# A change to a kernel

A Trainium2 kernel in Tile for eight cores. Each change is traced through the code before it is run; then its result is given, and at the end why.

## The inputs

From the reference program:

~~~python
D_MODEL = 1024
BATCH = 1
SEQ = 1024
DEPTH = 1
CTX_LEN = 256
GRID_W = 64
D_MIX = D_MODEL
RET_HEADS = 4
RET_DK = 64
RET_DV = 128
D_RET_QK = RET_HEADS * RET_DK
D_RET_V = RET_HEADS * RET_DV
FOURIER_GROUPS = 4
FOURIER_CH = 128
D_FOURIER = FOURIER_GROUPS * FOURIER_CH
D_IN = 2 * D_RET_QK + 3 * D_RET_V + D_FOURIER
D_FF = 2816
RET_CHUNK = 128
ROPE_BASE = 10000.0
N_MOD = 9
EPS = 1e-6
kernel_name = "hybrid_retention_fourier_macaron_dit_block"
_drawn_inputs = setup_float32
def setup_float32(seed: int = 0) -> dict:
    key = jax.random.key(0)
    ks = jax.random.split(key, 18)
    f32 = jnp.float32
    nrm = lambda k, shape, s: (jax.random.normal(k, shape, f32) * s)
    gain = lambda k, shape: 1.0 + 0.02 * jax.random.normal(k, shape, f32)
    base_decay = jnp.log(1.0 - 2.0 ** (-5.0 - jnp.arange(RET_HEADS, dtype=f32)))
    ret_log_decay = base_decay[None, None, :] * (1.0 + 0.05 * jax.random.normal(ks[11], (DEPTH, 2, RET_HEADS), f32))
    return {
        "x": nrm(ks[0], (BATCH, SEQ, D_MODEL), 1.0),
        "c": nrm(ks[1], (BATCH, D_MODEL), 1.0),
        "ctx": nrm(ks[2], (BATCH, CTX_LEN, D_MODEL), 1.0),
        "c_ctx": nrm(ks[3], (D_MODEL,), 1.0),
        "w_mod": nrm(ks[4], (DEPTH, D_MODEL, N_MOD * D_MODEL), 0.5 * D_MODEL ** -0.5),
        "b_mod": nrm(ks[5], (DEPTH, N_MOD * D_MODEL), 0.02),
        "norm_ffn1": gain(ks[6], (DEPTH, D_MODEL)),
        "w13_ffn1": nrm(ks[7], (DEPTH, D_MODEL, 2 * D_FF), D_MODEL ** -0.5),
        "w2_ffn1": nrm(ks[8], (DEPTH, D_FF, D_MODEL), D_FF ** -0.5),
        "norm_mix": gain(ks[9], (DEPTH, D_MODEL)),
        "w_in": nrm(ks[10], (DEPTH, D_MODEL, D_IN), D_MODEL ** -0.5),
        "ret_log_decay": ret_log_decay,
        "w_out": nrm(ks[12], (DEPTH, D_MIX, D_MODEL), D_MIX ** -0.5),
        "norm_ffn2": gain(ks[13], (DEPTH, D_MODEL)),
        "w13_ffn2": nrm(ks[14], (DEPTH, D_MODEL, 2 * D_FF), D_MODEL ** -0.5),
        "w2_ffn2": nrm(ks[15], (DEPTH, D_FF, D_MODEL), D_FF ** -0.5),
        "norm_final": gain(ks[16], (D_MODEL,)),
    }
def setup_float32(seed=0):
    import zlib
    import numpy as np
    out = dict(_drawn_inputs(seed))
    spreads = {}
    factors = {'norm_ffn1': 8.0, 'norm_mix': 32.967, 'norm_ffn2': 22.326, 'norm_final': 8.366}
    for name, (base, spread) in spreads.items():
        noise = np.random.default_rng([zlib.crc32(name.encode()), seed]).standard_normal(out[name].shape)
        drawn = base * np.exp(spread * noise) if base else spread * noise
        out[name] = __import__('jax').numpy.asarray(drawn.astype(out[name].dtype))
    for name, factor in factors.items():
        out[name] = (out[name] * factor).astype(out[name].dtype)
    return out
def setup_inputs():
    return {k: jnp.asarray(v).astype(jnp.bfloat16) for k, v in setup_float32(0).items()}
~~~

## The kernel

This version passes the check below. Parts that the changes do not touch are left out, as marked.

~~~python
from contextlib import ExitStack
import numpy as np
from concourse import mybir, bass
from concourse.libnrt import logical_to_physical_core_id, get_dma_mask_from_physical, PhysicalAddress
ALL = [list(range(8))]
BF = mybir.dt.bfloat16
F32 = mybir.dt.float32
ACT = mybir.ActivationFunctionType
OP = mybir.AluOpType
EPS = 1e-6
NJ = 11
def input_shard_spec():
    return {}
def _np_bf16(a):
    import ml_dtypes
    return np.asarray(a, dtype=np.float32).astype(ml_dtypes.bfloat16)
KC_D, KC_L, KC_XI, KC_Z, KC_ZC, KC_F0, KC_F1 = 0, 128, 256, 384, 385, 393, 394
KC_P0, KC_P1, KC_Q0, KC_Q1, KC_OH, KC_ROPE, KC_N = 395, 396, 397, 398, 399, 407, 407 + 192
def _core_consts():
    out = np.zeros((8, 128, KC_N), np.float32)
    m = np.arange(128)[:, None]
    c = np.arange(128)[None, :]
    inv = 10000.0 ** (-np.arange(16, dtype=np.float32) / 16)
    for r in range(8):
        p = r % 2
        d = (c - m) if p == 0 else (m - c)
        out[r, :, KC_D:KC_D + 128] = np.maximum(d, 0)
        out[r, :, KC_L:KC_L + 128] = 0.125 * (d >= 0)
        out[r, :, KC_XI:KC_XI + 128] = (c + 1) if p == 0 else (128 - c)
        out[r, :, KC_Z] = (127 - np.arange(128)) if p == 0 else np.arange(128)
        mm = 32 * np.arange(8)[None, :] + np.arange(32)[:, None]
        out[r, 0:32, KC_ZC:KC_ZC + 8] = (255 - mm) if p == 0 else mm
        f0, f1 = float(p == 0), float(p == 1)
        out[r, :, KC_F0], out[r, :, KC_F1] = f0, f1
# ... lines 35 to 38 left out
        t = 128 * r + np.arange(128)
        ang = np.concatenate([(t // 64)[:, None] * inv, (t % 64)[:, None] * inv], axis=-1)
        cs, sn = np.cos(ang), np.sin(ang)
        out[r, :, KC_ROPE:KC_ROPE + 64] = np.concatenate([cs, cs], axis=-1)
        out[r, :, KC_ROPE + 64:KC_ROPE + 128] = np.concatenate([-sn, sn], axis=-1)
    return out.reshape(1024, KC_N)
def _dft_tables():
    n = np.arange(1024)
    th = 2 * np.pi * ((n[:, None] * n[None, :]) % 1024) / 1024
    c, s = np.cos(th) / 32, np.sin(th) / 32
    tab = np.stack([c.reshape(1024, 2, 512), s.reshape(1024, 2, 512)], axis=0)
    return _np_bf16(tab.transpose(2, 0, 1, 3).reshape(4 * 1024, 512))
# ... lines 51 to 64 left out
SYNC = mybir.DependencyInfo(mybir.DependencyClass.Sync, mybir.DependencyReason.DATA)
def kernel(tc, ins, outs):
    with ExitStack() as ctx:
        _body(ctx, tc, ins, outs)
def _body(ctx, tc, ins, outs):
# ... lines 70 to 78 left out
    def pace(inst, depth=2):
        if len(paced) >= depth:
            after(inst, paced[-depth])
        paced.append(inst)
        return inst
    def after(inst, *gates):
        for g in gates:
            tc.add_manual_dep(inst.ins, g.ins.name, SYNC, reason="pace")
    with tc.manual_schedule(), tc.sbuf_pool(name="sb", bufs=1) as sb, tc.sbuf_pool(name="wk", bufs=2) as wk, \
            tc.psum_pool(name="psA", bufs=2) as psA, tc.psum_pool(name="psB", bufs=4) as psB:
        def T(shape, dt, name, tag=None):
            return sb.tile(shape, dt, name=name, tag=tag or name)
        def L(shape, dt, name, tag=None):
            return late.tile(shape, dt, name=name, tag=tag or name)
        def PA(shape, dt, name):
            return psA.tile(shape, dt, name=name, tag="A")
        def PB(shape, dt, name):
            return psB.tile(shape, dt, name=name, tag="B")
        def dummy_act(func):
            nc.scalar.activation(dumm[:], epst[:], func)
        def warm(ps, n, last=512):
            for i in range(n):
                w = 512 if i < n - 1 else last
                nc.tensor.matmul(ps[:, 0:w], ident, cht[:, 0:w], start=True, stop=True)
        epst = T([128, 1], F32, "epst")
        nc.vector.memset(epst[:], EPS)
# ... lines 105 to 111 left out
        rA = T([64, 8, 256], BF, "rA")
        rB = T([128, 8, 192], BF, "rB")
        rX = T([32, 8, 192], BF, "rX")
        rC = T([128, 8, 128], BF, "rC")
# ... lines 116 to 120 left out
        vec = early.tile([16, 128], BF, name="vec")
        vn1 = early.tile([8, 128], BF, name="vn1")
        vn = early.tile([24, 128], BF, name="vn")
        bm = early.tile([72, 128], BF, name="bm")
# ... lines 125 to 128 left out
        nc.scalar.dma_start(out=cht[:], in_=ch_d[:, :])
        chG, chT, ident, ones = (cht[:, i * 128:(i + 1) * 128] for i in range(4))
        dummy_act(ACT.Silu)
        nc.scalar.activation(vec[:], vec[:], ACT.Silu)
        dummy_act(ACT.Sqrt)
        nc.gpsimd.dma_start(out=vn1[:], in_=row(ins["norm_ffn1"][0]))
        nc.gpsimd.dma_start(out=bm[:], in_=row(ins["b_mod"][0]))
        xo = early.tile([128, 1024], BF, name="xo")
        xp = early.tile([128, 1024], BF, name="xp")
        xc = early.tile([64, 1024], BF, name="xc")
        nc.sync.dma_start(out=xo[:], in_=ins["x"][0, bass.ds(pid * 128, 128), :])
        nc.sync.dma_start(out=xp[:], in_=ins["x"][0, bass.ds(mate * 128, 128), :])
        nc.sync.dma_start(out=xc[0:32, :], in_=ins["ctx"][0, bass.ds(pid * 32, 32), :])
        nc.sync.dma_start(out=xc[32:64, :], in_=ins["ctx"][0, bass.ds(mate * 32, 32), :])
        wm1 = early.tile([128, 8, 256], BF, name="wm1")
        wmv = ins["w_mod"][0].rearrange("(k p) n -> p k n", p=128)
        nc.sync.dma_start(out=wm1[:], in_=wmv[:, :, bass.ds(pid * 256, 256)])
        def new_w13():
            return [T([128, 8, 2, 256 if i < 5 else 128], BF, f"w13_{i}", f"w13_{i}") for i in range(6)]
        def new_w2():
            return [T([128, 2 if i < 5 else 1, 1024], BF, f"w2_{i}", f"w2_{i}") for i in range(6)]
        w13t, w2t = new_w13(), new_w2()
        def load_w13(name, i, w13t):
            v = ins[name][0].rearrange("(k p) n -> p k n", p=128)
            n = 256 if i < 5 else 128
            return [nc.sync.dma_start(out=w13t[i][:, :, ab, :],
                                      in_=v[:, :, bass.ds(par * 1408 + ab * 2816 + i * 256, n)])
                    for ab in range(2)]
        def load_w2(name, i, w2t):
            n = 2 if i < 5 else 1
            v = ins[name][0][bass.ds(par * 1408 + i * 256, 128 * n), :]
            return nc.sync.dma_start(out=w2t[i][:], in_=v.rearrange("(j p) d -> p j d", p=128))
        wm2 = early.tile([128, 8, 896], BF, name="wm2")
# ... lines 162 to 182 left out
        win_tags = {0: "w13_0", 1: "w13_1", 4: "w13_2", 2: "win_d0", 3: "win_d1"}
        wint = {}
        wiv = ins["w_in"][0].rearrange("(k p) n -> p k n", p=128)
        def load_win(i, *gates, ks=(0, 1)):
            if ks[0] == 0:
                wint[i] = T([128, 8, 512], BF, f"win_{i}", win_tags[i])
            for hk in ks:
                after(pace(nc.sync.dma_start(out=wint[i][:, 4 * hk:4 * hk + 4, :],
                                             in_=wiv[:, 4 * hk:4 * hk + 4, i * 512:(i + 1) * 512])), *gates)
        wo = T([128, 8, 1024], BF, "wo")
        wov = ins["w_out"][0].rearrange("(k p) n -> p k n", p=128)
        def load_wo(q, gate):
            after(pace(nc.sync.dma_start(out=wo[:, 2 * q:2 * q + 2, :], in_=wov[:, 2 * q:2 * q + 2, :])), gate)
        late_stack = ctx.enter_context(ExitStack())
        shared = [t[:] for t in (all1, all2, *rsA, *rsB, rA, rB, rX, rC, rY, rF, xcat)]
        with tc.collective(replica_groups=ALL, shared_outs=shared, sems=16) as cc:
            sems = list(cc.sems)
            nsem = [0]
            def bcast(cc, sems, dst, src, **kw):
                s = nsem[0]
                nsem[0] += 1
                inc = cc.remote_dma_broadcast_einops(dst, src, remote_sem=sems[s], **kw)
                cc.wait_inc(sems[s], inc, acquire=[dst])
            def a2a(dst, src):
                bcast(cc, sems, dst[:], src[:], rearrange="R p S f -> S p R f")
            def pair_send(cc, sems, dst, src):
                s = nsem[0]
                nsem[0] += 1
                for arm in tc.SwitchCoreId([mybir.EngineType.Pool], n=128):
                    r = arm.logical % 8
                    peer = logical_to_physical_core_id(arm.logical - r + (r ^ 1), 0, trn_type="TRN2")
                    pa = PhysicalAddress.from_phys(peer)
                    mask = get_dma_mask_from_physical(arm.pa.phys, peer)
                    cc.remote_dma(dst, src, remote_sem=sems[s], pid=pa.pnc, routing_id=pa.rid,
                                  dma_engine_mask=mask)
                cc.wait_inc(sems[s], 16, acquire=[dst])
            ssq = T([128, 3], F32, "ssq")
            nc.vector.memset(ssq[:], 1.0)
            h = T([128, 8, 160], F32, "h")
            vT_ps = PB([128, 16], BF, "vT_ps")
            nc.tensor.transpose(vT_ps[:], vec[:], ident[0:16, 0:16])
            condT = T([128, 2, 8], BF, "condT")
            nc.vector.tensor_copy(condT[:], vT_ps[:].rearrange("p (s k) -> p s k", s=2))
            junk = early.tile([128, 1024], BF, name="junk")
            junk2 = early.tile([128, 1024], BF, name="junk2")
            nc.scalar.activation(junk[:], xo[:], ACT.Square, accum_out=ssq[:, 0:1])
            nc.vector.scalar_tensor_tensor(junk2[:], xp[:], 1.0, xp[:], op0=OP.mult, op1=OP.mult, accum_out=ssq[:, 1:2])
            xraw = [PB([128, 4, 160], BF, "xraw") for _ in range(2)]
            for k in range(8):
                nc.tensor.transpose(xraw[k // 4][:, k % 4, 32:160], xo[:, k * 128:(k + 1) * 128], ident)
            nc.scalar.activation(junk[0:64, :], xc[:], ACT.Square, accum_out=ssq[0:64, 2:3])
            for k in range(8):
                nc.tensor.transpose(xraw[k // 4][:, k % 4, 0:32], xc[0:32, k * 128:(k + 1) * 128], ident[0:32, 0:32])
            nc.scalar.activation(ssq[:], ssq[:], ACT.Sqrt, bias=epst[:], scale=1.0 / 1024)
            nc.vector.reciprocal(ssq[:], ssq[:])
            xr = [early.tile([128 if i < 2 else 64, 1024], BF, name=f"xr{i}") for i in range(3)]
            nc.vector.tensor_scalar(xr[0][:], xo[:], ssq[:, 0:1], None, op0=OP.mult)
            nc.vector.tensor_scalar(xr[1][:], xp[:], ssq[:, 1:2], None, op0=OP.mult)
            bT_ps = PB([128, 80], BF, "bT_ps")
            nc.tensor.transpose(bT_ps[:, 0:72], bm[:], ident[0:72, 0:72])
            nc.tensor.transpose(bT_ps[:, 72:80], vn1[:], ident[0:8, 0:8])
            ab0 = PA([128, 2, 512], F32, "ab")
            warm(ab0[:, 0, :], 4)
            m1_ps = PB([128, 2, 2], F32, "m1_ps")
            for b in range(2):
                for k in range(8):
                    nc.tensor.matmul(m1_ps[:, b, :], wm1[:, k, b * 128:(b + 1) * 128], condT[:, :, k],
                                     start=(k == 0), stop=(k == 7))
            dummy_act(ACT.Silu)
            mine1 = T([128, 4], F32, "mine1")
            mine1_i = nc.vector.tensor_copy(mine1[:], m1_ps[:].rearrange("p a b -> p (a b)"))
            after(w13_k[2], mine1_i)
            bcast(cc, sems, all1[:], mine1[:], repeat="R p f -> S p R f")
            nc.vector.tensor_scalar(xr[2][:], xc[:], ssq[0:64, 2:3], None, op0=OP.mult)
            xT = PA([128, 2, 8, 128], BF, "xT")
            xTc = PB([128, 8, 64], BF, "xTc")
            for i, dst in ((0, xT[:, 0]), (1, xT[:, 1]), (2, xTc)):
                for k in range(8):
                    n = 64 if i == 2 else 128
                    nc.tensor.transpose(dst[:, k, :], xr[i][:, k * 128:(k + 1) * 128], ident[0:n, 0:n])
            bT = T([128, 72], F32, "bT")
            nc.vector.tensor_copy(bT[:], bT_ps[:, 0:72])
            gT = T([128, 4, 8], F32, "gT")
            nc.vector.tensor_copy(gT[:, 0, :], bT_ps[:, 72:80])
            MT = T([128, 9, 8, 2], F32, "MT")
            mview = MT[:].rearrange("p j k s -> p (j k) s")
# ... lines 269 to 271 left out
            def scale_table(i, j):
                nc.vector.scalar_tensor_tensor(At[:, i], MT[:, j], 1.0,
                                               gT[:, i, :].unsqueeze(2).to_broadcast([128, 8, 2]),
                                               op0=OP.add, op1=OP.mult)
            scale_table(0, 1)
            xm = early.tile([128, 8, 2, 160], BF, name="xm")
            for k in range(8):
                am, bmm = At[:, 0, k, 0:1], MT[:, 0, k, 0:1]
                ac, bc = At[:, 0, k, 1:2], MT[:, 0, k, 1:2]
                nc.vector.tensor_scalar(xm[:, k, :, 32:160], xT[:, :, k, :], am, bmm, op0=OP.mult, op1=OP.add)
                nc.scalar.activation(xm[:, k, :, 0:32], xTc[:, k, :].rearrange("p (a b) -> p a b", a=2), ACT.Identity,
                                     bias=bc, scale=ac)
            hT = T([128, NJ, 320], BF, "hT")
            def mods2():
                m2_ps = PB([128, 7, 2], F32, "m2_ps")
                for b in range(7):
                    for k in range(8):
                        nc.tensor.matmul(m2_ps[:, b, :], wm2[:, k, b * 128:(b + 1) * 128], condT[:, :, k],
                                         start=(k == 0), stop=(k == 7))
                mine2 = T([128, 14], F32, "mine2")
                nc.vector.tensor_copy(mine2[:], m2_ps[:].rearrange("p a b -> p (a b)"))
                bcast(cc, sems, all2[:], mine2[:], repeat="R p f -> S p R f")
            for j in range(NJ):
                ab = PA([128, 2, 512], F32, "ab") if j else ab0
                wt = w13t[j // 2]
                order = [(s, k) for k in range(8) for s in range(2)] if j == 0 else [(s, k) for s in range(2) for k in range(8)]
                for s, k in order:
                    nc.tensor.matmul(ab[:, s, 0:320], wt[:, k, s, (j % 2) * 128:(j % 2) * 128 + 128],
                                     xm[:, k, :, :], start=(k == 0), stop=(k == 7))
                if j == 0:
                    for half in range(2):
                        nc.vector.tensor_copy(h[:, half * 4:half * 4 + 4, :], xraw[half][:])
                sl = wk.tile([128, 320], F32, name="sl", tag="sl")
                nc.scalar.activation(sl[:, 0:320], ab[:, 0, 0:320], ACT.Silu)
                nc.vector.tensor_tensor(hT[:, j, 0:320], sl[:, 0:320], ab[:, 1, 0:320], op=OP.mult)
                if j == 7:
                    mods2()
                    vT2 = PB([128, 24], BF, "vT2")
                    nc.tensor.transpose(vT2[:], vn[:], ident[0:24, 0:24])
                    nc.vector.tensor_copy(gT[:, 1:4, :], vT2[:].rearrange("p (s k) -> p s k", s=3))
                if j == 5:
                    for i in (0, 1, 4):
                        load_win(i)
            nc.vector.tensor_tensor(mview[:, 16:72, :], all2[:].rearrange("p r (b s) -> p (r b) s", s=2),
                                    bT[:, 16:72].unsqueeze(2).to_broadcast([128, 56, 2]), op=OP.add)
            scale_table(1, 4)
            scale_table(2, 7)
            gates = T([128, 2, 8, 2], F32, "gates")
            nc.vector.tensor_scalar(gates[:, 0], MT[:, 2], 0.5, None, op0=OP.mult)
            nc.vector.tensor_scalar(gates[:, 1], MT[:, 8], 0.5, None, op0=OP.mult)
            lgf = T([128, 8], F32, "lgf")
            lg = T([128, 1], F32, "lg")
            nc.vector.tensor_tensor(lgf[:], lgall[:], kc[:, KC_OH:KC_OH + 8], op=OP.mult)
# ... lines 325 to 335 left out
            xi_t = T([64, 128], F32, "xi_t")
            zeta = T([128, 2], F32, "zeta")
            zetac = T([32, 8], F32, "zetac")
            nc.vector.tensor_copy(xi_t[:], dec_all[0:64, 128:256])
            for i in range(2):
                nc.vector.tensor_scalar(zeta[:, i:i + 1], dec_all[:, 256:257], 0.125, fl[i], op0=OP.mult, op1=OP.mult)
            nc.vector.tensor_scalar(zetac[:], dec_all[0:32, 257:265], 0.125, None, op0=OP.mult)
            early_cm.__exit__(None, None, None)
            late = late_stack.enter_context(tc.sbuf_pool(name="late", bufs=1, reuse_waits="tile"))
            class Norm:
                def __init__(self, name, pool, sq, lo, n):
                    self.n, self.sq, self.lo = n, sq, lo
                    self.nm = pool([128, 512], F32, "nm")
                    self.rt = T([128, 1], F32, f"rt_{name}")
                    self.rb = self.nm[:, 256:256 + n]
                def sums(self):
                    n = self.n
                    for d in range(8):
                        nc.tensor.matmul(self.nm[0:n, 0:1], self.sq[:, d, self.lo:self.lo + n], ones[:, 0:1],
                                         start=(d == 0), stop=(d == 7))
                    nc.scalar.activation(self.rt[0:n], self.nm[0:n, 0:1], ACT.Sqrt, bias=epst[0:n], scale=1.0 / 1024)
                def root(self):
                    n = self.n
                    nc.vector.reciprocal(self.rt[0:n], self.rt[0:n])
                    self.dg = wk.tile([128, 128], F32, name="dg", tag="dg")
                    nc.vector.tensor_scalar(self.dg[0:n, 0:n], ident[0:n, 0:n], self.rt[0:n], None, op0=OP.mult)
                def rows(self):
                    n = self.n
                    nc.tensor.matmul(self.rb, onesf[0:n, :], self.dg[0:n, 0:n], start=True, stop=True)
                def scaled(self, lo, q):
                    n = self.n
                    tn = wk.tile([128, 4, 96], F32, name="tn", tag="tn")
                    nc.vector.tensor_tensor(tn[:, :, 0:n], h[:, 4 * q:4 * q + 4, lo:lo + n],
                                            self.rb.unsqueeze(1).to_broadcast([128, 4, n]), op=OP.mult)
                    return tn
                def modulate(self, dst, lo, ai, bi, segs, qs=(0, 1)):
                    for q in qs:
                        tn = self.scaled(lo, q)
                        for dd in range(4):
                            d = 4 * q + dd
                            for (a, b, s) in segs:
                                sc_, bi_ = At[:, ai, d, s:s + 1], MT[:, bi, d, s:s + 1]
                                if (dd + s) % 2 == 1:
                                    nc.scalar.activation(dst(d, a, b), tn[:, dd, a:b], ACT.Identity, bias=bi_, scale=sc_)
                                else:
                                    self.final = nc.vector.tensor_scalar(dst(d, a, b), tn[:, dd, a:b], sc_, bi_, op0=OP.mult, op1=OP.add)
            class Down:
                def __init__(self, cc, sems, w2t, mov, n, lo, segs, gate, sq, recv, snd):
                    self.__dict__.update(locals())
                    self.per = 8 // len(recv)
                    self.held = ()
                def step(self, d):
                    n, lo, per = self.n, self.lo, self.per
                    y = PB([128, 512], F32, "y")
                    for j in range(NJ):
                        nc.tensor.matmul(y[:, 0:2 * n], self.w2t[j // 2][:, j % 2, d * 128:(d + 1) * 128],
                                         self.mov(j), start=(j == 0), stop=(j == NJ - 1))
                    c, o_ = d // per, d % per
                    for (a, b, s) in self.segs:
                        self.last = nc.scalar.activation(self.snd[c][:, o_, a:b], y[:, n + a:n + b], ACT.Copy, scale=self.gate[:, d, s:s + 1])
                    if o_ == per - 1 and c not in self.held:
                        pair_send(self.cc, self.sems, self.recv[c][:], self.snd[c][:])
# ... lines 398 to 400 left out
                def join(self, c):
                    r = slice(c * self.per, (c + 1) * self.per)
                    hv = h[:, r, self.lo:self.lo + self.n]
                    nc.vector.tensor_tensor(hv, self.recv[c][:], hv, op=OP.add)
                    nc.scalar.activation(self.sq[:, r, 0:self.n], hv, ACT.Square)
# ... lines 406 to 409 left out
            hT3 = hT[:].rearrange("p j (i c) -> p j i c", i=2)
            xn = T([128, 8, 160], BF, "xn")
            segsA, segsB = ((0, 32, 1), (32, 96, 0)), ((0, 64, 0),)
            dA = Down(cc, sems, w2t, lambda j: hT3[:, j, :, 0:96], 96, 0, segsA, gates[:, 0], sqA, rsA, sndA)
            dB = Down(cc, sems, w2t, lambda j: hT3[:, j, :, 96:160], 64, 96, segsB, gates[:, 0], sqB, rsB, sndB)
            xnA = lambda d, a, b: xn[:, d, a:b]
            for d in range(8):
                dA.step(d)
                if d == 3:
                    dummy_act(ACT.Sqrt)
            for d in range(8):
                dB.step(d)
                if d == 0:
                    dA.join(0)
                if d == 3:
                    dA.join(1)
                    nA = Norm("A", PA, sqA, 0, 96)
                if d == 5:
                    dB.join(0)
                if d == 6:
                    nA.sums()
                    nA.root()
            nA.rows()
            ckp = PB([128, 512], F32, "ckp")
            warm(ckp[:], 4)
            nA.modulate(xnA, 0, 1, 3, segsA, (0,))
            dB.join(1)
            dB.join(2)
            load_win(2, dB.last)
            for q in range(2):
                load_wo(q, dB.last)
            load_win(3, dB.last, ks=(0,))
            dft = [T([128, 8, 512], BF, f"dft_{i}", f"w13_{3 + i}") for i in range(2)]
            sA = L([64, 8, 256], BF, "sA")
            sB = L([128, 8, 192], BF, "sB")
            sX = L([32, 8, 192], BF, "sX")
            sC = L([128, 8, 128], BF, "sC")
            G = L([128, 8, 128], BF, "G")
            dup = lambda ap, n: ap.unsqueeze(2).to_broadcast([ap.shape[0], 4, 2, n])
            sh = lambda ap: ap.rearrange("p (h t) f -> p h t f", t=2)
            cvp = PB([128, 512], F32, "cvp")
            cvp2 = PB([128, 512], F32, "kps")
            def ctx_proj(ps, w, lo, ks):
                for k in ks:
                    nc.tensor.matmul(ps[0:32, 0:512 - lo], xn[:, k, 0:32], wint[w][:, k, lo:512], start=(k == 0), stop=(k == 7))
            uT = PA([128, 4, 128], F32, "uT")
            def u_proj(g, lo):
                for k in range(8):
                    nc.tensor.matmul(uT[:, g, lo:lo + 64], wint[4][:, k, g * 128:(g + 1) * 128],
                                     xn[:, k, 32 + lo:96 + lo], start=(k == 0), stop=(k == 7))
            ctx_proj(ckp, 0, 256, range(0, 4))
            dB.join(3)
            nB = Norm("B", PB, sqB, 0, 64)
            nB.sums()
            ctx_proj(cvp, 1, 0, range(0, 3))
            warm(cvp2[:], 2)
            nA.modulate(xnA, 0, 1, 3, segsA, (1,))
            nB.root()
# ... lines 468 to 470 left out
            for g in range(4):
                u_proj(g, 0)
            nB.modulate(lambda d, a, b: xn[:, d, 96 + a:96 + b], 96, 1, 3, segsB)
            for t in range(2):
                nc.scalar.activation(sh(sX[:, :, 0:64])[:, :, t, :], ckp[0:32, 0:256].rearrange("p (h f) -> p h f", h=4), ACT.Copy)
            for t in range(2):
                nc.scalar.activation(sh(sX[:, :, 64:192])[:, :, t, :], cvp[0:32, :].rearrange("p (h f) -> p h f", h=4), ACT.Copy)
            a2a(rX, sX)
            kps = cvp2[:, 0:256]
            for k in range(8):
                nc.tensor.matmul(kps, xn[:, k, 32:160], wint[0][:, k, 256:512], start=(k == 0), stop=(k == 7))
            vps = [PB([128, 256], F32, "vps") for _ in range(2)]
            for i in range(2):
                for k in range(8):
                    nc.tensor.matmul(vps[i][:], xn[:, k, 32:160], wint[1][:, k, 256 * i:256 * i + 256], start=(k == 0), stop=(k == 7))
            qps = PA([128, 256], F32, "qps")
            for k in range(8):
                nc.tensor.matmul(qps[:], xn[:, k, 32:160], wint[0][:, k, 0:256], start=(k == 0), stop=(k == 7))
            def load_dft(cs, hk, gate):
                after(pace(nc.sync.dma_start(out=dft[cs][:, 4 * hk:4 * hk + 4, :],
                                             in_=dft_d[bass.ds(par * 2048 + cs * 1024 + hk * 512, 512), :]
                                             .rearrange("(k p) n -> p k n", p=128))), gate)
            rc = L([128, 8, 64], F32, "rc")
            rsn = L([128, 8, 2, 32], F32, "rsn")
            qkr = L([128, 8, 64], BF, "qkr")
            for half, ps in ((1, kps), (0, qps[:])):
                hs = slice(4 * half, 4 * half + 4)
                ps4 = ps.rearrange("p (h t d) -> p h t d", h=4, t=2)
                cosb = kc[:, KC_ROPE:KC_ROPE + 64].unsqueeze(1).to_broadcast([128, 4, 64])
                rot_i = nc.vector.tensor_tensor(rc[:, hs, :], ps.rearrange("p (h d) -> p h d", h=4), cosb, op=OP.mult)
                for t in range(2):
                    sb_ = kc[:, KC_ROPE + 64 + 32 * t:KC_ROPE + 96 + 32 * t].unsqueeze(1).to_broadcast([128, 4, 32])
                    nc.vector.tensor_tensor(rsn[:, hs, t, :], ps4[:, :, 1 - t, :], sb_, op=OP.mult)
                nc.vector.tensor_tensor(qkr[:, hs, :], rc[:, hs, :], rsn[:, hs].rearrange("p h t d -> p h (t d)"), op=OP.add)
                if half:
                    load_dft(0, 0, rot_i)
                else:
                    load_dft(0, 1, rot_i)
                    nc.gpsimd.tensor_copy(sh(sB[:, :, 0:64]), dup(qkr[:, 4:8, :], 64))
                    kzx = L([32, 8, 64], BF, "kzx")
                    nc.vector.tensor_tensor(kzx[:], rX[:, :, 0:64], zetac[:].unsqueeze(2).to_broadcast([32, 8, 64]), op=OP.mult)
            for i in range(2):
                for t in range(2):
                    nc.scalar.activation(sh(sB[:, :, 64:192])[:, 2 * i:2 * i + 2, t, :],
                                         vps[i][:].rearrange("p (h f) -> p h f", h=2), ACT.Copy)
            a2a(rB, sB)
            qkT = [PB([64, 4, 128], BF, "qkT") for _ in range(2)]
            for i in range(4):
                nc.tensor.transpose(qkT[1][:, i, :], qkr[:, 4 + i, :], ident)
            for g in range(4):
                u_proj(g, 64)
            for i in range(4):
                nc.tensor.transpose(qkT[0][:, i, :], qkr[:, i, :], ident)
            uTs = L([128, 4, 128], BF, "uTs")
            nc.scalar.activation(uTs[:], uT[:], ACT.Copy)
            uc = PB([128, 4, 128], F32, "uc")
            for g in range(4):
                nc.tensor.matmul(uc[:, g, :], uTs[:, g, :], chG, start=True, stop=True)
            nc.vector.tensor_copy(sh(sA[:, :, 128:256]), dup(qkT[1][:], 128))
            nc.vector.tensor_copy(sh(sA[:, :, 0:128]), dup(qkT[0][:], 128))
            a2a(rA, sA)
            for t in range(2):
                nc.scalar.activation(sh(sC[:])[:, :, t, :], uc[:], ACT.Copy)
            a2a(rC, sC)
            dummy_act(ACT.Silu)
            def gate_proj(t):
                gp = PB([128, 4, 128], F32, "gp")
                for h_ in range(4):
                    for k in range(8):
                        nc.tensor.matmul(gp[:, h_, :], wint[2 + t][:, k, h_ * 128:(h_ + 1) * 128], xn[:, k, 32:160],
                                         start=(k == 0), stop=(k == 7))
                nc.scalar.activation(sh(G[:])[:, :, t, :], gp[:], ACT.Silu)
            kz = L([128, 2, 8, 64], BF, "kz")
            for i in range(2):
                kz_i = nc.vector.tensor_scalar(kz[:, i], rB[:, :, 0:64], zeta[:, i:i + 1], None, op0=OP.mult)
            s0p = PB([64, 128], F32, "s0p")
            for c in range(8):
                nc.tensor.matmul(s0p[:], kzx[:, c, :], rX[:, c, 64:192], start=(c == 0), stop=(c == 7))
            u = PA([64, 8, 128], F32, "u")
            for c in range(8):
                nc.tensor.matmul(u[:, c, :], kz[:, 0, c, :], rB[:, c, 64:192], start=True, stop=False)
                nc.tensor.matmul(u[:, c, :], kz[:, 1, 7 - c, :], rB[:, 7 - c, 64:192], start=False, stop=True)
            sc = PA([128, 8, 128], F32, "sc")
            for c in range(8):
                nc.tensor.matmul(sc[:, c, :], rA[:, c, 128:256], rA[:, c, 0:128], start=True, stop=True)
            Sf = L([64, 8, 128], F32, "Sf")
            Sp = L([64, 2, 8, 128], BF, "Sp")
            qxi = L([64, 8, 128], BF, "qxi")
            scT = L([128, 8, 128], BF, "scT")
            xiv = xi_t[:].unsqueeze(1).to_broadcast([64, 4, 128])
            for i in range(2):
                nc.gpsimd.tensor_tensor(qxi[:, 4 * i:4 * i + 4], rA[:, 4 * i:4 * i + 4, 0:128], xiv, op=OP.mult)
            nc.vector.tensor_copy(Sf[:, 0, :], s0p[:])
            def chain(i):
                nc.vector.scalar_tensor_tensor(Sf[:, i + 1, :], Sf[:, i, :], decay[0:64], u[:, i, :], op0=OP.mult, op1=OP.add)
            def mask(i):
                r = slice(2 * i, 2 * i + 2)
                return nc.vector.tensor_tensor(scT[:, r, :], sc[:, r, :], maskT[:].unsqueeze(1).to_broadcast([128, 2, 128]), op=OP.mult)
            def flagged(i, way):
                r = slice(4 * i, 4 * i + 4)
                if way == 0 or i == 0:
                    nc.scalar.activation(Sp[:, way, r, :], Sf[:, r, :], ACT.Copy, scale=fl[way][0:64])
                else:
                    nc.vector.tensor_scalar(Sp[:, way, r, :], Sf[:, r, :], fl[way][0:64], None, op0=OP.mult)
            for i in range(3):
                chain(i)
            flagged(0, 0)
            flagged(0, 1)
            for i in range(3, 7):
                mask(i - 3)
                chain(i)
            flagged(1, 0)
            flagged(1, 1)
            gate_proj(0)
            dummy_act(ACT.Sqrt)
            for hk in range(2):
                load_dft(1, hk, kz_i)
            load_win(3, kz_i, ks=(1,))
            for q in range(2, 4):
                load_wo(q, kz_i)
            w13u, w2u = new_w13(), new_w2()
            loads = load_w13("w13_ffn2", 0, w13u)
            o = [PB([128, 4, 128], F32, "o") for _ in range(2)]
            for i in range(2):
                for c in range(4 * i, 4 * i + 4):
                    nc.tensor.matmul(o[i][:, c % 4, :], scT[:, c, :], rB[:, c, 64:192], start=(c % 4 == 0), stop=False)
            for c in range(8):
                oc = o[c // 4][:, c % 4, :]
                nc.tensor.matmul(oc, qxi[:, c, :], Sp[:, 0, c, :], start=False, stop=False)
                nc.tensor.matmul(oc, qxi[:, c, :], Sp[:, 1, 7 - c, :], start=False, stop=(c % 4 == 3))
            sY = L([128, 8, 128], BF, "sY")
            sF = L([128, 8, 128], BF, "sF")
            X = PB([128, 512], F32, "X")
            Y = PB([128, 512], F32, "Y")
            def token_dft(ps, cs, cr):
                for c in cr:
                    nc.tensor.matmul(ps[:], rC[:, c, :], dft[cs][:, c, :], start=(c == 0), stop=(c == 7))
            token_dft(X, 0, range(8))
            st = L([128, 8, 6], F32, "st")
            mv = L([128, 8, 2], F32, "mv")
            nb = L([128, 8], F32, "nb")
            yg = L([128, 8, 128], BF, "yg", "rsn")
            yT = [PA([128, 4, 128], BF, "yT") for _ in range(2)]
            half = lambda i: range(4 * i, 4 * i + 4)
            def gn_stats(i):
                for c in half(i):
                    nc.vector.bn_stats(st[:, c, :], o[i][:, c % 4, :])
            def gn_aggr(i):
                for c in half(i):
                    nc.vector.bn_aggr(mv[:, c, :], st[:, c, :])
                rng = slice(4 * i, 4 * i + 4)
                nc.scalar.activation(mv[:, rng, 1], mv[:, rng, 1], ACT.Sqrt, bias=epst[:])
            def gn_scale(i):
                rng = slice(4 * i, 4 * i + 4)
                nc.vector.reciprocal(mv[:, rng, 1], mv[:, rng, 1])
                nc.vector.scalar_tensor_tensor(nb[:, rng], mv[:, rng, 0], -1.0, mv[:, rng, 1], op0=OP.mult, op1=OP.mult)
            def gn_norm(c):
                nc.scalar.activation(yg[:, c, :], o[c // 4][:, c % 4, :], ACT.Identity, bias=nb[:, c:c + 1], scale=mv[:, c, 1:2])
# ... lines 629 to 637 left out
            for c in half(1):
                nc.vector.tensor_scalar(yg[:, c, :], o[1][:, c % 4, :], mv[:, c, 0:1], mv[:, c, 1:2],
                                        op0=OP.subtract, op1=OP.mult)
            def turn_y(i):
                for c in half(i):
                    nc.tensor.transpose(yT[i][:, c % 4, :], yg[:, c, :], ident)
            token_dft(Y, 1, range(4))
            turn_y(0)
            token_dft(Y, 1, range(4, 6))
            turn_y(1)
            token_dft(Y, 1, range(6, 8))
            nc.scalar.activation(sY[:, 0:4, :], yT[0][:], ACT.Copy)
            nc.vector.tensor_copy(sY[:, 4:8, :], yT[1][:])
            a2a(rY, sY)
            tx = [L([128, 4, 128], F32, f"tx{i}") for i in range(2)]
            for i in range(2):
                nc.scalar.activation(tx[i][:], X[:].rearrange("p (a b) -> p a b", a=4), ACT.Copy,
                                     scale=kc[:, KC_P0 + i:KC_P0 + i + 1])
            for i in range(2):
                nc.vector.scalar_tensor_tensor(sF[:, 4 * i:4 * i + 4, :], Y[:].rearrange("p (a b) -> p a b", a=4),
                                               kc[:, KC_Q0 + i:KC_Q0 + i + 1], tx[i][:], op0=OP.mult, op1=OP.add)
            a2a(rF, sF)
            dummy_act(ACT.Silu)
            gate_proj(1)
            dummy_act(ACT.Sqrt)
            z = L([128, 8, 128], BF, "z")
            zg = L([128, 8, 128], BF, "zg")
            nc.vector.tensor_tensor(zg[:], rY[:], G[:], op=OP.mult)
            zf = L([128, 4, 128], BF, "zf")
            sh2 = lambda t: t[:].rearrange("p (h t) f -> p h t f", t=2)
            nc.vector.tensor_tensor(z[:, 0:4, :], sh2(zg)[:, :, 0, :], sh2(zg)[:, :, 1, :], op=OP.add)
            ho = [PB([128, 8, 64], F32, "ho") for _ in range(2)]
            def w_out(p, ks):
                for d in range(8):
                    for k in ks:
                        nc.tensor.matmul(ho[p][:, d, :], wo[:, k, d * 128:(d + 1) * 128], z[:, k, 64 * p:64 * p + 64],
                                         start=(d == 0 and k == 0), stop=(d == 7 and k == 7))
            w_out(0, range(0, 4))
            z_i = nc.vector.tensor_tensor(zf[:], sh2(rF)[:, :, 0, :], sh2(rF)[:, :, 1, :], op=OP.add)
            zp = PB([128, 4, 128], F32, "zp")
            nc.tensor.matmul(zp[:].rearrange("p h f -> p (h f)"), chT, zf[:].rearrange("p h f -> p (h f)"), start=True, stop=True)
            nc.scalar.activation(z[:, 4:8, :], zp[:], ACT.Copy)
            w_out(1, range(0, 4))
            sq2 = L([128, 8, 128], BF, "sq2", "sC")
            n2 = [Norm(f"m{p}", PA, sq2, 64 * p, 64) for p in range(2)]
            tno = L([128, 8, 64], F32, "tno")
            def mul_out(p):
                nc.vector.tensor_tensor(tno[:], ho[p][:], MT[:, 5, :, 0].unsqueeze(2).to_broadcast([128, 8, 64]), op=OP.mult)
            def add_out(p, q):
                dq = slice(4 * q, 4 * q + 4)
                hv = h[:, dq, 32 + 64 * p:96 + 64 * p]
                nc.vector.tensor_tensor(hv, tno[:, dq, :], hv, op=OP.add)
                nc.scalar.activation(sq2[:, dq, 64 * p:64 * p + 64], hv, ACT.Square)
            def mod_send(p):
                n2[p].modulate(lambda d, a, b: xcat[:, p, 0, d, a:b], 32 + 64 * p, 2, 6, segsB)
                pair_send(cc, sems, xcat[:, p, 1], xcat[:, p, 0])
            for p in range(2):
                w_out(p, range(4, 8))
            ab_f = PB([128, 2, 256], F32, "ab4")
            wtile = ab_f[:].rearrange("p a b -> p (a b)")
            warm(wtile, 2)
            mul_out(0)
            add_out(0, 0)
# ... lines 701 to 703 left out
            n2[0].rows()
            warm(wtile, 9)
            mod_send(0)
            mul_out(1)
# ... lines 708 to 711 left out
            def up2(a, b, j, ps):
                wt = w13u[j // 2]
                for s, dst in enumerate((a, b)):
                    for k in range(8):
                        lhs = wt[:, k, s, (j % 2) * 128:(j % 2) * 128 + 128]
                        if ps is None:
                            nc.tensor.matmul(dst[:, 0:256], lhs, xcat[:, :, :, k, :], start=(k == 0), stop=(k == 7))
                        else:
                            nc.tensor.matmul(dst[:, 128 * ps:128 * ps + 128], lhs, xcat[:, ps, :, k, :],
                                             start=(k == 0), stop=(k == 7))
            def act2(a, b, j):
                sl = wk.tile([128, 320], F32, name="sl", tag="sl")
                nc.scalar.activation(sl[:, 0:256], a[:, 0:256], ACT.Silu)
                nc.vector.tensor_tensor(hT[:, j, 0:256], sl[:, 0:256], b[:, 0:256], op=OP.mult)
            abs_ = [ab_f] + [PB([128, 2, 256], F32, "ab4") for _ in range(3)] + [PA([128, 2, 512], F32, "ab2") for _ in range(2)]
            n2[1].sums()
            n2[1].root()
# ... lines 729 to 732 left out
            mod_send(1)
            dummy_act(ACT.Silu)
            for i, x in enumerate(loads):
                after(pace(x), z_i if i < 5 else n2[0].final if i < 7 else n2[1].final)
        late_stack.close()
        last = late_stack.enter_context(tc.sbuf_pool(name="last", bufs=1, reuse_waits="tile"))
        def Z(shape, dt, name):
            return last.tile(shape, dt, name=name)
# ... lines 741 to 744 left out
        with tc.collective(replica_groups=ALL, shared_outs=[t[:] for t in (*rs2A, *rs2B)] + [fin_all[:, p] for p in range(2)], sems=10) as cc:
# ... lines 746 to 750 left out
            for j in range(6, NJ):
                ab = PA([128, 2, 512], F32, "ab2")
                up2(ab[:, 0, :], ab[:, 1, :], j, None)
                act2(ab[:, 0, :], ab[:, 1, :], j)
            dummy_act(ACT.Sqrt)
            ov = out[0].rearrange("(r p t) d -> p t r d", p=2, t=64)
            class Last(Down):
                def __init__(self, p, rs):
                    per = 8 // len(rs)
                    snd = [Z([128, per, 64], BF, f"snd2_{p}_{i}") for i in range(len(rs))]
                    sq3 = Z([128, 8, 64], BF, f"sq3_{p}")
                    Down.__init__(self, cc, sems, w2u, lambda j: hT[:, j, 128 * p:128 * p + 128], 64, 32 + 64 * p, segsB,
                                  gates[:, 1], sq3, rs, snd)
                    self.p = p
                    self.fT = Z([128, 8, 64], BF, f"fT{p}")
                    self.fin = Z([64, 1024], BF, f"fin{p}")
                def sums(self, *cs):
                    if 0 in cs:
                        self.nm = PB([128, 512], F32, "nm")
                    for d in [d for c in cs for d in range(c * self.per, (c + 1) * self.per)]:
                        nc.tensor.matmul(self.nm[0:64, 0:1], self.sq[:, d, :], ones[:, 0:1], start=(d == 0), stop=(d == 7))
                def join(self, c):
                    Down.join(self, c)
                    r = slice(c * self.per, (c + 1) * self.per)
                    nc.vector.tensor_tensor(self.fT[:, r, :], h[:, r, self.lo:self.lo + 64],
                                            gT[:, 3, r].unsqueeze(2).to_broadcast([128, self.per, 64]), op=OP.mult)
                def turn(self, c):
                    if c == 0:
                        self.fps = [PA([64, 8, 128], BF, "fps") for _ in range(2)]
                    for d in range(c * self.per, (c + 1) * self.per):
                        nc.tensor.transpose(self.fps[d // 5][:, d % 5, :], self.fT[:, d, :], ident)
                def finish(self):
                    p = self.p
                    nm = self.nm
                    rt = Z([64, 1], F32, f"rtf_{p}")
                    nc.scalar.activation(rt[:], nm[0:64, 0:1], ACT.Sqrt, bias=epst[0:64], scale=1.0 / 1024)
                    nc.vector.reciprocal(rt[:], rt[:])
                    fv = self.fin[:].rearrange("p (a b) -> p a b", a=8)
                    nc.vector.tensor_scalar(fv[:, 0:5, :], self.fps[0][:, 0:5, :], rt[:], None, op0=OP.mult)
                    nc.scalar.activation(fv[:, 5:8, :], self.fps[1][:, 0:3, :], ACT.Copy, scale=rt[:])
                def store(self):
                    p = self.p
                    for arm in tc.SwitchCoreId([mybir.EngineType.Pool], n=128):
                        zero = arm.logical - arm.logical % 8
                        if arm.logical == zero:
                            for q in range(2):
                                inc = sum(bin(link(zero + t, zero)[1]).count("1") for t in range(4 * q, 4 * q + 4))
                                cc.wait_inc(sems[self.s + q], inc, acquire=[fin_all[:, p, 4 * q:4 * q + 4]])
                    for arm in tc.SwitchCoreId([mybir.EngineType.SP], n=128):
                        if arm.logical % 8 == 0:
                            for q in range(2):
                                nc.sync.dma_start(out=ov[p, :, 4 * q:4 * q + 4], in_=fin_all[:, p, 4 * q:4 * q + 4])
            def link(a, b):
                pa, pb = (logical_to_physical_core_id(x, 0, trn_type="TRN2") for x in (a, b))
                return PhysicalAddress.from_phys(pb), get_dma_mask_from_physical(pa, pb)
# ... lines 806 to 854 left out
~~~

## The check

Each version is built for the chip and then run in the instruction-level simulator with its race detector on. The run must end, and the outputs must be finite and agree with the reference within bounds. A version can fail by a data race, a semaphore race, a deadlock, NaN or inf, wrong values, a read of memory that it has not written, or a refusal by the build. The simulator fills memory that was never written with NaN and refuses most reads of bytes that still belong to an earlier tile. Tile gives a tile its slot at its first write; tiles of one tag take their slots in the order in which the code first writes them, while other ready work may be reordered; a deadlock over slots is found when the kernel is built.

## Change 1, to the kernel above

~~~diff
--- before.py
+++ after.py
@@ -231,8 +231,6 @@
             for k in range(8):
                 nc.tensor.transpose(xraw[k // 4][:, k % 4, 32:160], xo[:, k * 128:(k + 1) * 128], ident)
             nc.scalar.activation(junk[0:64, :], xc[:], ACT.Square, accum_out=ssq[0:64, 2:3])
-            for k in range(8):
-                nc.tensor.transpose(xraw[k // 4][:, k % 4, 0:32], xc[0:32, k * 128:(k + 1) * 128], ident[0:32, 0:32])
             nc.scalar.activation(ssq[:], ssq[:], ACT.Sqrt, bias=epst[:], scale=1.0 / 1024)
             nc.vector.reciprocal(ssq[:], ssq[:])
             xr = [early.tile([128 if i < 2 else 64, 1024], BF, name=f"xr{i}") for i in range(3)]
@@ -242,7 +240,7 @@
             nc.tensor.transpose(bT_ps[:, 0:72], bm[:], ident[0:72, 0:72])
             nc.tensor.transpose(bT_ps[:, 72:80], vn1[:], ident[0:8, 0:8])
             ab0 = PA([128, 2, 512], F32, "ab")
-            warm(ab0[:, 0, :], 4)
+            warm(ab0[:, 0, :], 5)
             m1_ps = PB([128, 2, 2], F32, "m1_ps")
             for b in range(2):
                 for k in range(8):
@@ -298,7 +296,10 @@
                 for s, k in order:
                     nc.tensor.matmul(ab[:, s, 0:320], wt[:, k, s, (j % 2) * 128:(j % 2) * 128 + 128],
                                      xm[:, k, :, :], start=(k == 0), stop=(k == 7))
-                if j == 0:
+                if j == 1:
+                    for k in range(8):
+                        nc.tensor.transpose(xraw[k // 4][:, k % 4, 0:32], xc[0:32, k * 128:(k + 1) * 128], ident[0:32, 0:32])
+                if j == 2:
                     for half in range(2):
                         nc.vector.tensor_copy(h[:, half * 4:half * 4 + 4, :], xraw[half][:])
                 sl = wk.tile([128, 320], F32, name="sl", tag="sl")
@@ -436,9 +437,8 @@
             dB.join(1)
             dB.join(2)
             load_win(2, dB.last)
-            for q in range(2):
-                load_wo(q, dB.last)
-            load_win(3, dB.last, ks=(0,))
+            load_win(3, dB.last)
+            load_wo(0, dB.last)
             dft = [T([128, 8, 512], BF, f"dft_{i}", f"w13_{3 + i}") for i in range(2)]
             sA = L([64, 8, 256], BF, "sA")
             sB = L([128, 8, 192], BF, "sB")
@@ -504,11 +504,10 @@
                 nc.vector.tensor_tensor(qkr[:, hs, :], rc[:, hs, :], rsn[:, hs].rearrange("p h t d -> p h (t d)"), op=OP.add)
                 if half:
                     load_dft(0, 0, rot_i)
-                else:
-                    load_dft(0, 1, rot_i)
                     nc.gpsimd.tensor_copy(sh(sB[:, :, 0:64]), dup(qkr[:, 4:8, :], 64))
                     kzx = L([32, 8, 64], BF, "kzx")
                     nc.vector.tensor_tensor(kzx[:], rX[:, :, 0:64], zetac[:].unsqueeze(2).to_broadcast([32, 8, 64]), op=OP.mult)
+            load_dft(0, 1, rot_i)
             for i in range(2):
                 for t in range(2):
                     nc.scalar.activation(sh(sB[:, :, 64:192])[:, 2 * i:2 * i + 2, t, :],
@@ -527,22 +526,22 @@
             for g in range(4):
                 nc.tensor.matmul(uc[:, g, :], uTs[:, g, :], chG, start=True, stop=True)
             nc.vector.tensor_copy(sh(sA[:, :, 128:256]), dup(qkT[1][:], 128))
+            kz = L([128, 2, 8, 64], BF, "kz")
+            for i in range(2):
+                kz_i = nc.vector.tensor_scalar(kz[:, i], rB[:, :, 0:64], zeta[:, i:i + 1], None, op0=OP.mult)
             nc.vector.tensor_copy(sh(sA[:, :, 0:128]), dup(qkT[0][:], 128))
             a2a(rA, sA)
             for t in range(2):
                 nc.scalar.activation(sh(sC[:])[:, :, t, :], uc[:], ACT.Copy)
             a2a(rC, sC)
             dummy_act(ACT.Silu)
-            def gate_proj(t):
-                gp = PB([128, 4, 128], F32, "gp")
-                for h_ in range(4):
+            def gate_proj(t, h0, h1):
+                gp = PB([128, h1 - h0, 128], F32, "gp")
+                for h_ in range(h0, h1):
                     for k in range(8):
-                        nc.tensor.matmul(gp[:, h_, :], wint[2 + t][:, k, h_ * 128:(h_ + 1) * 128], xn[:, k, 32:160],
+                        nc.tensor.matmul(gp[:, h_ - h0, :], wint[2 + t][:, k, h_ * 128:(h_ + 1) * 128], xn[:, k, 32:160],
                                          start=(k == 0), stop=(k == 7))
-                nc.scalar.activation(sh(G[:])[:, :, t, :], gp[:], ACT.Silu)
-            kz = L([128, 2, 8, 64], BF, "kz")
-            for i in range(2):
-                kz_i = nc.vector.tensor_scalar(kz[:, i], rB[:, :, 0:64], zeta[:, i:i + 1], None, op0=OP.mult)
+                nc.scalar.activation(sh(G[:])[:, h0:h1, t, :], gp[:], ACT.Silu)
             s0p = PB([64, 128], F32, "s0p")
             for c in range(8):
                 nc.tensor.matmul(s0p[:], kzx[:, c, :], rX[:, c, 64:192], start=(c == 0), stop=(c == 7))
@@ -581,12 +580,12 @@
                 chain(i)
             flagged(1, 0)
             flagged(1, 1)
-            gate_proj(0)
+            gate_proj(0, 0, 4)
+            gate_proj(1, 0, 2)
             dummy_act(ACT.Sqrt)
             for hk in range(2):
                 load_dft(1, hk, kz_i)
-            load_win(3, kz_i, ks=(1,))
-            for q in range(2, 4):
+            for q in range(1, 4):
                 load_wo(q, kz_i)
             w13u, w2u = new_w13(), new_w2()
             loads = load_w13("w13_ffn2", 0, w13u)
@@ -658,7 +657,7 @@
                                                kc[:, KC_Q0 + i:KC_Q0 + i + 1], tx[i][:], op0=OP.mult, op1=OP.add)
             a2a(rF, sF)
             dummy_act(ACT.Silu)
-            gate_proj(1)
+            gate_proj(1, 2, 4)
             dummy_act(ACT.Sqrt)
             z = L([128, 8, 128], BF, "z")
             zg = L([128, 8, 128], BF, "zg")
~~~

### Trace

1. Hunks in order.
 - (a) The eight `xc` transposes into `xraw[..][:, :, 0:32]` leave the opening section.
 - (b) `warm(ab0[:, 0, :], 4)` becomes 5.
 - (c) The transposes now run at `j == 1`; the copies `xraw` to `h` move from `j == 0` to `j == 2`. This holds two slots of PSUM tag B for longer.
 - (d) `load_win(3, dB.last)` loads both halves at once; only `load_wo(0)` stays there.
 - (e) The `sB` copy on GpSimd and `kzx` move into the `half == 1` trip; `load_dft(0, 1, rot_i)` moves behind the loop.
 - (f) `kz` moves between the two `sA` copies; `gate_proj` takes `h0, h1`.
 - (g) `gate_proj(0, 0, 4)` and `gate_proj(1, 0, 2)` run together; `load_wo` later covers 1 to 3.
 - (h) `gate_proj(1, 2, 4)` replaces the later full call.

2. Is every byte of `xraw` written before the `h` copy? At the opening, k = 0..7 writes columns 32:160 of `xraw[k // 4][:, k % 4]`. At `j == 1`, k = 0 writes `xraw[0][:, 0, 0:32]`, k = 4 writes `xraw[1][:, 0, 0:32]`, and k = 7 writes `xraw[1][:, 3, 0:32]`. The `j == 2` copies come later in the code, so the dependence on those transposes is tracked. Each row starts at 320 bytes times `k % 4`, and each write is 64 bytes, so the bf16 transposes fill aligned whole words. They overwrite without accumulating, and no open accumulation group shares that bank.

3. Are the operands alive at `j == 1`? `xc` is an `early` tile, and `early_cm.__exit__` comes after the whole loop. `xr[2]` is written from `xc` and does not change it. `ident` belongs to `cht`, used to the end. Output [128, 32] from input [32, 128] with `ident[0:32, 0:32]` is the shape used before. Live operands of the right shape.

4. Does holding `xraw` until `j == 2` starve tag B? First writes: `vT_ps`, `xraw[0]`, `xraw[1]`, `bT_ps` fill the four slots. `m1_ps` takes the one freed when `condT` is copied. `xTc` needs a fifth: `m1_ps` is freed by the `mine1` copy, which needs only the `wm1` matmuls. `xTc` could never wait for `xraw` earlier either, since the former copy at `j == 0` followed matmuls that read `xm`, which reads `xTc`. The next printed tag B tile is `m2_ps` at `j == 7`, after the `j == 2` copies. Lines 269 to 271 are left out and no printed line ties them to `xraw`. Thus no cycle among the printed lines.

5. Who reads `h` early? The first printed readers are the `dA.join` calls, after all `NJ` trips. The Vector copy at `j == 2` waits for PE transposes issued at `j == 1`, and PE's `j == 2` matmuls need no `h`. The `j = 2` tile of tag A waits for `ab0`, released by the `j = 0` multiply, which is ahead of the copy. Tag A is unaffected.

6. The fifth `warm` matmul writes `ab0[:, 0, 0:512]` with `start=True, stop=True`, one bank of 512 fp32. The first `j == 0` matmul to that side has `start=True` and overwrites 0:320; the rest is never read. Harmless.

7. Weight loads. `load_win(3, dB.last)` with the default `ks=(0, 1)` allocates `wint[3]` once and writes k 0:4 and 4:8. Its second call is removed, so nothing is loaded twice. `wo`: q = 0 early, then 1, 2, 3, which covers all eight k. `pace` links each DMA to the second one before it, always backwards in code. `load_win(3)` no longer waits for `kz_i`; does that expose a reuse? The printed `win_d1` has no other user, and slot waits are Tile's in any case. The queue order ends with `load_dft(0, ..)`, `load_dft(1, ..)`, `load_wo(1..3)`, all gated on Vector instructions that need none of the later loads.

8. Rope trips. First trip `half = 1`: `hs` is 4:8, so `qkr[:, 4:8]` is complete when GpSimd copies it to `sB[:, :, 0:64]`. Both are SBUF, legal for GpSimd. Second trip `half = 0` writes `qkr[:, 0:4]`, disjoint bytes. After the loop `rot_i` is the `half == 0` instruction, as the former gate was. `load_dft(0, 1)` fills k 4:8 of `dft[0]`, read by `token_dft(X, 0, range(8))` later.

9. `kzx` now blocks Vector on `rX` before the `half == 0` rope. Can a peer's send of `sX` depend on that? `sX` comes from ScalarE copies of `ckp` and `cvp`, and those matmuls read `xn[:, :, 0:32]`, all ahead of it in the code. `a2a(rX, sX)` precedes the loop and its `wait_inc` acquires `rX`. No cross-core cycle there.

10. `kz` blocks Vector on `rB` before the second `sA` copy. `a2a(rB, sB)` stands earlier; `sB` needs the GpSimd copy of `qkr[:, 4:8]` and ScalarE copies of `vps`. Neither needs `sA` on any core. `rA` is sent after `rB` on each core, so even a wait on the sending queue meets sends in that order. `sems[nsem]` follows unchanged call order: rX, rB, rA, rC. `zeta` was written before the `late` pool opened, and `kz_i` exists before its users. The semaphores keep their pairing.

11. Slots around the delayed `qkT[0]` read: `qkT[1]`, `qkT[0]`, `uc`, `s0p` fit four slots, and earlier `kps`, `vps` and `nm` are freed by Vector and ScalarE work ahead of it. Does PE blocking on `s0p` stop those frees? They need PE results already issued, so it does not.

12. `gate_proj`. For (1, 0, 2), `gp` is [128, 2, 128], h_ = 0, 1 writes `gp[:, 0]`, `gp[:, 1]`, and `G` view gets heads 0:2 for t = 1. For (1, 2, 4), h_ = 2 writes index 0 and reads columns 256:384; h_ = 3 writes index 1. Heads 2:4 follow. Together with (0, 0, 4), all of `G` is written before `zg`. Each k group ends before the next `start`, so clearing the bank's bits costs nothing. `wint[3]` columns 0:256 are read with all eight k, which step 7 shows loaded by then.

13. Extra tag B tile: `s0p`, `gp`, `gp`, `o[0]`, `o[1]`, `X`, `Y`. At `Y`, the live ones are `o[0]`, `o[1]`, `X`, `Y`: exactly four. Both `gp` tiles are released by their Silu activations, issued ahead of the normalisation work, and `s0p` by the `Sf[:, 0, :]` copy. Those ScalarE reads wait only for the gate matmuls, ahead of `o` on PE. The late `gp` takes a slot freed by `gn_norm`, `tx` or `sF`, none of which waits for it. The build finds no slot cycle here.

14. Weighing. No tile grows and no shape becomes illegal. The riskiest new access is the late write of `xraw[..][:, :, 0:32]` with two tag B slots held; the `j == 2` copy behind it and `mods2` only at `j == 7` close it. The next is `kz` ahead of the second `sA` copy, closed by `a2a(rB, sB)` needing nothing from `sA`. The forecast is a pass, with small doubt for the omitted lines.

Verdict before the run: it passes the check (chance of passing: 90 in 100).

### Result

The version passed the check.

## Why change 1 passed

A near version read memory that it had not written, or went out of bounds:

~~~text
concourse.bass_interp.WorkerFailure: Worker process crashed during simulation: 1 (exit code 1), 2 (exit code 1), 3 (exit code 1), 4 (exit code 1), 5 (exit code 1), 7 (exit code 1), 8 (exit code 1)
Worker 1 raised RuntimeError: Attempt to read data for sbuf tensor win_3_1723 (id: 102) accessed memory that's uninitialized
(The other workers' errors are in this exception's `raised`, and on stderr.)
~~~

From that version to this one:

~~~diff
--- before.py
+++ after.py
@@ -438,7 +438,6 @@
             dB.join(2)
             load_win(2, dB.last)
-            for q in range(2):
-                load_wo(q, dB.last)
-            load_win(3, dB.last, ks=(0,))
+            load_win(3, dB.last)
+            load_wo(0, dB.last)
             dft = [T([128, 8, 512], BF, f"dft_{i}", f"w13_{3 + i}") for i in range(2)]
             sA = L([64, 8, 256], BF, "sA")
@@ -587,6 +586,5 @@
             for hk in range(2):
                 load_dft(1, hk, kz_i)
-            load_win(3, kz_i, ks=(1,))
-            for q in range(2, 4):
+            for q in range(1, 4):
                 load_wo(q, kz_i)
             w13u, w2u = new_w13(), new_w2()
~~~

The place most easily broken is the early `gate_proj(1, 0, 2)`. It runs right after `gate_proj(0, 0, 4)` and reads `wint[3][:, k, h_ * 128:(h_ + 1) * 128]` for all k = 0..7 and h_ = 0, 1, though only the column half 0:256 is used. So both k halves of `wint[3]` must be written earlier in the code. `load_win(3, dB.last)` does that: the default `ks=(0, 1)` issues k 0:4 and 4:8 before the gate matmuls, and Tile orders each read behind its write.

In the near version only `load_win(3, dB.last, ks=(0,))` stood there. `load_win(3, kz_i, ks=(1,))` came after `gate_proj(1, 0, 2)`. Tile derives a read's dependences from accesses already traced, so the matmuls with k = 4..7 had no write to wait for. The message names `win_3_1723` and memory "that's uninitialized"; it names no reader, but the likely first one is the matmul h_ = 0, k = 4.

The kernel before the change kept the same split safely: its only `gate_proj(1)` came after `a2a(rF, sF)`, long after both halves. The `wo` reordering is harmless, since `w_out` follows all four pieces. The rule comes from the code and the message.

On a chip. No chip run of this version is shown, and a pass in the simulator leaves that open.

The trace in hindsight. The forecast was right. Steps 7 and 12 together decided it: `load_win(3, dB.last)` writes k 0:4 and 4:8, and the early gate call reads "with all eight k". Step 14 ranks the late `xraw` write and the moved `kz` as riskiest and leaves out this early read, which the near version shows to be the place that breaks.

Step 7 is false where it says "The queue order ends with" the `load_dft` and `load_wo(1..3)` loads: `load_w13("w13_ffn2", 0, w13u)` issues more on the same queue directly after `load_wo`. Step 4 leaned on left-out lines for tag B, and the pass settles that doubt for the build. Its reason why `xTc` "could never wait for `xraw`" does not hold as given: the former copy at `j == 0` followed the matmuls in the code but read only `xraw`, so it depended on none of them. The step's other point, that the `mine1` copy frees `m1_ps`, is what gives `xTc` its slot.

To carry over. When a change moves part of a computation earlier, list every slice of each operand it reads, along the contraction index as well as the output columns, and check that every load of those slices precedes it in the code. A weight loaded in halves is not ready because its first half is.
